# A change to a kernel

A Trainium2 kernel in raw Bass. Each change is traced through the code before it is run; then its result is given, and at the end why.

## The inputs

From the reference program:

~~~python
D_MODEL = 1024
BATCH = 1
SEQ = 512
DEPTH = 1
D_MIX = D_MODEL
D_PLE = 256
DA = D_MIX // 2
HA = 4
DA_V = DA // HA
DA_QK = DA_V // 2
DB = D_MIX - DA
HB = 16
DB_H = DB // HB
D_IN = 3 * DA + 3 * DB
GRID_W = 64
WIN_R = 8
WIN_C = 16
Q_COLS = 16
K_COLS = 32
ROPE_THETA = 10000.0
EPS = 1e-6
Q_BLOCK = 128
NEG = -1e30
N_GROUPS = 4
EXPERTS_PER_GROUP = 8
N_EXPERTS = N_GROUPS * EXPERTS_PER_GROUP
TOP_K = 2
D_EXPERT = 512
MOE_BLOCK = 128
DEPTH_2 = 2
CTX_LEN = 256
NORM_EPS = 1e-6
N_MIXERS = 2
GQA_HEADS = 16
GQA_KV_HEADS = 4
GQA_GROUP = GQA_HEADS // GQA_KV_HEADS
GQA_HEAD_DIM = 64
GQA_WIDTH = GQA_HEADS * GQA_HEAD_DIM
GQA_KV_WIDTH = GQA_KV_HEADS * GQA_HEAD_DIM
GQA_IN_COLS = 2 * GQA_KV_WIDTH + 2 * GQA_WIDTH
GQA_CTX_COLS = 2 * GQA_KV_WIDTH
MLA_HEADS = 16
MLA_NOPE = 64
MLA_ROPE = 32
MLA_V = 64
MLA_Q_LORA = 384
MLA_KV_LORA = 256
MLA_WIDTH = MLA_HEADS * MLA_V
MLA_CTX_COLS = MLA_KV_LORA + MLA_ROPE
MLA_IN_COLS = MLA_CTX_COLS + MLA_Q_LORA + MLA_WIDTH
def setup_inputs(seed=0):
    out = dict(first_inputs(seed))
    for name, value in second_inputs(seed + 1).items():
        if name != "x":
            out[name + "_2"] = value
    return out
def setup_inputs(seed=0):
    import zlib
    import numpy as np
    out = dict(_drawn_inputs(seed))
    spreads = {}
    factors = {'g_qa': 3.269,
     'g_ka': 3.58,
     'lam_k2': 8.0,
     'g_qb': 8.0,
     'g_kb': 8.0,
     'rpb': 2.919,
     'g_plg': 8.0,
     'g_ple': 6.802,
     'ctx_2': 7.205,
     'c_ctx_2': 2.834,
     'l0_b_mod_2': 8.0,
     'l0_norm_2': 8.0,
     'l0_q_norm_2': 8.0,
     'l0_k_norm_2': 8.0,
     'l1_b_mod_2': 8.0,
     'l1_norm_2': 8.0,
     'l1_kv_a_norm_2': 8.0,
     'l1_q_a_norm_2': 8.0,
     'l1_w_q_b_2': 4.831,
     'l1_q_norm_2': 8.0,
     'l1_k_nope_norm_2': 8.0,
     'l1_k_rope_norm_2': 8.0}
    for name, (base, spread) in spreads.items():
        noise = np.random.default_rng([zlib.crc32(name.encode()), seed]).standard_normal(out[name].shape)
        drawn = base * np.exp(spread * noise) if base else spread * noise
        out[name] = __import__('jax').numpy.asarray(drawn.astype(out[name].dtype))
    for name, factor in factors.items():
        out[name] = (out[name] * factor).astype(out[name].dtype)
    return out
~~~

## The kernel

This version passes the check below. Parts that the changes do not touch are left out, as marked.

~~~python
import math
from contextlib import ExitStack, contextmanager
import numpy as np
import concourse.bass as bass
import concourse.mybir as mybir
from concourse.alu_op_type import AluOpType as ALU
F32 = mybir.dt.float32
I32 = mybir.dt.int32
ACT = mybir.ActivationFunctionType
AX = mybir.AxisListType
ds = bass.ds
P = 128
D = 1024
DK = D // P
GRID_W, ROWS, CB = 64, 8, 16
SEQ, CTX = 512, 256
XT, CT = SEQ // P, CTX // P
AT = XT + CT
# ... lines 19 to 22 left out
N_GROUPS, PER_GROUP, D_EXPERT = 4, 8, 512
N_EXPERTS = N_GROUPS * PER_GROUP
CAP = 64
MAX_BLOCKS = 2 * SEQ // CAP + N_EXPERTS
# ... lines 27 to 61 left out
def constants():
# ... lines 63 to 67 left out
    fields = dict(
        ident=np.eye(P, dtype=np.float32),
        ones=np.ones((P, P), np.float32),
        before=np.triu(np.ones((P, P), np.float32), 1),
# ... lines 72 to 79 left out
        block_no=np.tile(np.arange(MAX_BLOCKS, dtype=np.float32), (P, 1)),
# ... lines 81 to 86 left out
def slot_ids():
    tok = np.arange(XT)[None, :] * P + np.arange(P)[:, None]
    out = np.zeros((P, 2, XT, 2), np.int32)
    for s in range(2):
        out[:, s, :, 0] = 2 * tok
        out[:, s, :, 1] = 2 * (s * SEQ + tok)
    return out.reshape(P, -1)
def half_ids():
    h = np.zeros((P, 2), np.int32)
    h[P // 2:] = 1
    return h
# ... lines 98 to 126 left out
def stage(nc, name, start=0, software_dma=(), **sems):
    made = {k: [nc.alloc_semaphore(f"{name}_{k}{'' if n is None else i}") for i in range(n or 1)]
            for k, n in sems.items()}
    every = [x for got in made.values() for x in got]
    if start:
        for k, got in made.items():
            for x in got:
                if k not in software_dma:
                    nc.gpsimd.sem_inc(x, start)
    with nc.Block() as block:
        yield block, {k: got if sems[k] else got[0] for k, got in made.items()}
    nc.clear_and_free_semaphores(every)
    nc.all_engine_barrier(sem_only=True)
class Chain:
    def __init__(self, eng, sem, base=0):
        self.eng, self.sem, self.base, self.n = eng, sem, base, 0
# ... lines 143 to 156 left out
    chain(dve.scalar_tensor_tensor(out=v, in0=root, scalar=0.5, in1=v, op0=ALU.mult, op1=ALU.add))
# ... lines 158 to 160 left out
def norm_transpose(nc, name, m, src, K, T, gain, shift, out, spill=None):
    W = K * P
# ... lines 163 to 165 left out
    with ExitStack() as c:
        sb = lambda n, s: c.enter_context(nc.sbuf_tensor(f"{name}_{n}", s, F32))
        squares, xn = sb("squares", [P, W]), sb("xn", [P, 2, W])
# ... lines 169 to 171 left out
        with stage(nc, name, start=1, act_chain=None, dve_chain=None, sd_done=2, rs_done=2, xn_done=2,
                   turned=2, out_done=2, spilled=2) as (block, s):
            @block.scalar
            def _(act):
                def body(i):
                    chain = Chain(act, s["act_chain"], 1 + 2 * i)
                    for p in range(2):
# ... lines 179 to 181 left out
                        act.activation(sd[:, p:p + 1], ss[:, p:p + 1], ACT.Sqrt, bias=m["eps"],
                                       scale=1.0 / W).then_inc(s["sd_done"][p], 1)
# ... lines 184 to 186 left out
            def _(dve):
                def body(i):
# ... lines 189 to 200 left out
                    for p in range(2):
# ... lines 202 to 207 left out
                        else:
                            chain(dve.tensor_tensor(o, v, of_tile(gain, t), ALU.mult))
                            dve.tensor_tensor(o, o, of_tile(shift, t), ALU.add).then_inc(s["out_done"][p], 1)
# ... lines 211 to 221 left out
            if spill is not None:
                @block.sync
                def _(sp):
                    def body(i):
                        for p in range(2):
                            sp.wait_ge(s["xn_done"][p], 1 + i + 1)
                            sp.dma_start(spill[ds(2 * i + p, 1)].rearrange("a p d -> p (a d)"), xn[:, p, :]).then_inc(s["spilled"][p], 16)
# ... lines 229 to 231 left out
def dense(nc, name, lhs, KT, T, w, n_chunks, width, emit, both=True, col0=0, links=0):
    pairs, NB, H = n_chunks // 2, 4, T // 2
    with ExitStack() as c:
        wb = c.enter_context(nc.sbuf_tensor(f"{name}_w", [P, 2, KT, width], F32))
        tmp = c.enter_context(nc.sbuf_tensor(f"{name}_tmp", [P, 2, width], F32))
        ps = c.enter_context(nc.psum_tensor(f"{name}_ps", [P, NB, 512], F32))
        with stage(nc, name, start=1, loaded=2, mm=NB, ev=NB, dve_chain=None, act_chain=None) as (block, s):
# ... lines 239 to 243 left out
            def _(sp):
                def load(i, cp):
                    sp.dma_start(wb[:, cp], src[:, :, ds(col0 + (2 * i + cp) * width, width)]).then_inc(s["loaded"][cp], 16)
# ... lines 247 to 274 left out
            def emptying(eng, is_act, sem):
                units = [u for u in range(2 * T) if not both or u % 2 == is_act]
                def body(i, cps):
                    chain = Chain(eng, sem, 1 + i * (len(units) * links))
                    for u in units:
# ... lines 280 to 282 left out
                        eng.wait_ge(s["mm"][b], 1 + i * H + u // NB + 1)
                        emit(eng, is_act, u % T, 2 * i + u // T, ps[:, b, 0:width], tmp[:, is_act], chain).then_inc(s["ev"][b], 1)
                        if links:
                            eng.wait_ge(s["ev"][b], 1 + i * H + u // NB + 1)
# ... lines 287 to 294 left out
def dense_t(nc, name, act_t, KT, tokens, w, col0, n_chunks, emit):
    pieces = [(a, min(512, tokens - a)) for a in range(0, tokens, 512)]
    NB, CW = 4, 512
    with ExitStack() as c:
        wb = c.enter_context(nc.sbuf_tensor(f"{name}_w", [P, 2, KT, CW], F32))
        ps = c.enter_context(nc.psum_tensor(f"{name}_ps", [P, NB, 512], F32))
        with stage(nc, name, start=1, loaded=2, mm=NB, ev=NB) as (block, s):
# ... lines 302 to 305 left out
            def _(sp):
                for cc in range(n_chunks):
# ... lines 308 to 310 left out
                    sp.dma_start(wb[:, cc % 2], src[:, :, col0 + cc * CW:col0 + (cc + 1) * CW]).then_inc(s["loaded"][cc % 2], 16)
# ... lines 312 to 326 left out
def head_norms(nc, name, m, T, jobs):
    J = len(jobs)
    with ExitStack() as c:
        sb = lambda n, s: c.enter_context(nc.sbuf_tensor(f"{name}_{n}", s, F32))
# ... lines 331 to 333 left out
        with stage(nc, name, start=1, squared=None, summed=None, rooted=None, scaled=None, turned=None, done=None, dve_chain=None) as (block, s):
            @block.scalar
            def _(act):
                def body(t):
# ... lines 338 to 340 left out
                    for j, (x, H, d, _, _) in enumerate(jobs):
                        act.wait_ge(s["summed"], 1 + t * J + j + 1)
                        act.wait_ge(s["scaled"], 1 + t * J)
                        act.activation(st[j][:, 1, :], st[j][:, 0, :], ACT.Sqrt, bias=m["eps"], scale=1.0 / d).then_inc(s["rooted"], 1)
                loop(act, T, body)
            @block.vector
            def _(dve):
                def body(t):
                    chain = Chain(dve, s["dve_chain"], 1 + t * (5 * J + sum(1 for q in jobs if q[4])))
                    for j in range(J):
                        dve.wait_ge(s["squared"], 1 + t * J + j + 1)
                        dve.wait_ge(s["rooted"], 1 + t * J)
                        dve.tensor_reduce(st[j][:, 0, :], sq[j][:], AX.X, ALU.add).then_inc(s["summed"], 1)
                    for j, (x, H, d, cos, rot) in enumerate(jobs):
                        dve.wait_ge(s["rooted"], 1 + t * J + j + 1)
                        chain(inverse_root(dve, chain, st[j][:, 0, :], st[j][:, 1, :], d, st[j][:, 3, :], st[j][:, 2, :]))
                        dve.tensor_tensor(x(t), x(t), st[j][:, 2, :].unsqueeze(2).to_broadcast([P, H, d]), ALU.mult).then_inc(s["scaled"], 1)
                    turns = 0
                    for j, (x, H, d, cos, rot) in enumerate(jobs):
# ... lines 360 to 364 left out
                        if rot:
# ... lines 366 to 368 left out
                            dve.tensor_tensor(xr, xr, tw[j][:], ALU.add).then_inc(s["done"], 1)
                        else:
                            dve.tensor_tensor(x(t), x(t), cc, ALU.mult).then_inc(s["done"], 1)
                loop(dve, T, body)
            @block.gpsimd
            def _(pool):
                def body(t):
                    for j, (x, H, d, cos, rot) in enumerate(jobs):
# ... lines 377 to 380 left out
                        pool.wait_ge(s["done"], 1 + t * J)
# ... lines 382 to 390 left out
def attention(nc, name, m, pairs, U, nh, dv, q_src, k_src, v_src, out, gate=None, split=False,
              stage_k=(True, True), combine=None, bias=None, tiles=XT, ktiles=XT):
    NU = len(U)
    R = split or P
    NS = nh if split else 1
    KT = ktiles
    heads = 1 if combine is not None else nh
    W = 1024 if KT > 4 else 512
# ... lines 399 to 401 left out
        cut = [list(range(lo, hi))] if n <= 3 and bias is not None else [list(range(lo, lo + (n + 1) // 2)), list(range(lo + (n + 1) // 2, hi))]
        pieces.append([x for x in cut])
    order = [(p, u, i) for p in range(2) for u in range(NU) for i in range(nh)]
# ... lines 405 to 410 left out
    with ExitStack() as c:
        sb = lambda n, s: c.enter_context(nc.sbuf_tensor(f"{name}_{n}", s, F32))
# ... lines 413 to 418 left out
        S = c.enter_context(nc.psum_tensor(f"{name}_S", [P, 4, 512], F32))
# ... lines 420 to 429 left out
        with stage(nc, name, start=1, staged=2, vstaged=2, zeroed=None, tq=None, tk=None, eq=None, ek=None, scored=4,
# ... lines 431 to 441 left out
            def _(pool):
                if not split:
                    pool.memset(kT[:], 0.0).then_inc(s["zeroed"], 1)
                def body(i):
# ... lines 446 to 460 left out
                    for p in range(2):
                        for u, (t, lo, hi) in enumerate(U):
                            b, before = par(p, u)
                            for x in range(nh):
# ... lines 465 to 468 left out
                                pool.tensor_tensor(w, w, rc[:, b, x:x + 1].to_broadcast([P, (hi - lo) * P]), ALU.mult).then_inc(s["weighted"][x], 1)
                loop(pool, pairs, body)
            @block.sync
            def _(sp):
# ... lines 473 to 484 left out
                def refill(i):
                    for p in range(2):
                        sp.wait_ge(s["tq"], 1 + 2 * i + p + 1)
                        sp.sem_inc(s["reload"], 1)
                        sp.wait_ge(s["tk"], 1 + sum(stage_k) * i + sum(stage_k[:p + 1]))
                        sp.sem_inc(s["reload"], 1)
                        for b in range(2):
                            sp.wait_ge(s["pv"][b], 1 + i * NU + sum(1 for y in range((p + 1) * NU) if y % 2 == b))
                            sp.sem_inc(s["reload"], 1)
                        if bias is not None:
                            sp.wait_ge(s["em_done"][p], 1 + i + 1)
                        sp.sem_inc(s["reload"], 1)
# ... lines 497 to 580 left out
            def empty_weights(eng, act, i, p, u, x):
                b, before = par(p, u)
                for n, kts in enumerate(pieces[u]):
# ... lines 584 to 586 left out
                    eng.wait_ge(s["turned"][bank], 1 + i * per_bank + use + 1)
                    eng.wait_ge(s["pv"][b], 1 + i * NU + before)
                    copy(nc, eng, act, pT[:, b, x, kts[0]:kts[-1] + 1, :],
                         Tp[:, bank, 0:len(kts) * P].rearrange("p (k q) -> p k q", q=P)).then_inc(s["emptied"][bank], 1)
            def highest(dve, i, p, u, x):
# ... lines 592 to 595 left out
                if bias is None:
                    dve.wait_ge(s["exped"][x], 1 + count(i, p, u))
                    dve.tensor_reduce(nm[:, b, x:x + 1], scores_of(x, lo, n), AX.X, ALU.max, negate=True).then_inc(s["maxed"][x], 1)
                else:
# ... lines 600 to 606 left out
                    dve.tensor_tensor(w, scores_of(x, 0, n).rearrange("p (d r k) -> p d r k", r=WIN_R, k=CB),
                                      EM[:, p, x, at:at + n], ALU.add).then_inc(s["maxed"][x], 1)
                    dve.wait_ge(s["maxed"][x], 1 + count(i, p, u) + 1)
                    dve.tensor_reduce(nm[:, b, x:x + 1], pr[:, b, x, 0:n * P], AX.X, ALU.max, negate=True).then_inc(s["lowered"][x], 1)
            def invert(dve, i, p, u, x, chain):
                b, before = par(p, u)
                dve.wait_ge(s["exped"][x], 1 + count(i, p, u) + 1)
                if combine is not None and x == 1:
                    chain(dve.reciprocal(rc[:, b, 1:2], sm[:, b, 1:2]))
                    dve.tensor_scalar(rc[:, b, 1:2], rc[:, b, 1:2], combine, None, ALU.mult).then_inc(s["inverted"][1], 1)
# ... lines 617 to 619 left out
            def _(dve):
                def body(i):
                    chain = Chain(dve, s["dve_chain"], 1 + i * 2 * NU)
                    for p in range(2):
# ... lines 624 to 633 left out
                        for u in range(NU):
                            if combine is not None:
# ... lines 636 to 639 left out
                                w0, w1 = pr[:, b, 0, 0:(hi - lo) * P], pr[:, b, 1, 0:(hi - lo) * P]
                                dve.scalar_tensor_tensor(out=w0, in0=w0, scalar=rc[:, b, 0:1], in1=w1, op0=ALU.mult,
                                                         op1=ALU.add).then_inc(s["weighted"][0], 1)
# ... lines 643 to 697 left out
def bias_table(nc, name, m, rpb, table):
# ... lines 699 to 701 left out
    with ExitStack() as c:
        pad = c.enter_context(nc.sbuf_tensor(f"{name}_pad", [P, 2, wide], F32))
        with stage(nc, name, zero=None, loaded=None, stored=None) as (block, s):
# ... lines 705 to 708 left out
            def _(sp):
# ... lines 710 to 712 left out
                for cc in range(CB):
                    sp.dma_start(table[cc].rearrange("(a h) (r c) -> (h r) a c", a=2, c=3 * CB),
                                 pad[0:q, :, CB - 1 - cc:CB - 1 - cc + 3 * CB]).then_inc(s["stored"], 16)
                sp.wait_ge(s["stored"], 16 * CB)
def scale_tables(nc, name, jobs):
    with stage(nc, name, chain=None) as (block, s):
# ... lines 719 to 734 left out
def modulation(nc, name, m, w, b_cols, b_gate, norm, gain, shift, gate, conds):
    NC = 3 * D // 512
    with ExitStack() as c:
        sb = lambda n, s: c.enter_context(nc.sbuf_tensor(f"{name}_{n}", s, F32))
        wb = sb("w", [P, 2, DK, 1024])
        sc = sb("silu", [P, DK, 2])
# ... lines 741 to 745 left out
        with stage(nc, name, loaded=2, silu=None, mm=None, zeroed=None, rows_done=None, turned=None,
# ... lines 747 to 749 left out
            def _(sp):
                sp.dma_start(bg[:], b_gate).then_inc(s["bg"], 16)
                for x in range(3):
                    if x == 2:
                        sp.wait_ge(s["mm"], 1)
                    sp.dma_start(wb[:, x % 2], src[:, :, x * 1024:(x + 1) * 1024]).then_inc(s["loaded"][x % 2], 16)
            @block.scalar
            def _(act):
                act.activation(sc[:], m["cond"].rearrange("p (k c) -> p k c", c=2), ACT.Silu).then_inc(s["silu"], 1)
            @block.tensor
            def _(pe):
                pe.wait_ge(s["silu"], 1)
# ... lines 762 to 779 left out
            def _(dve):
# ... lines 781 to 790 left out
                for t in range(AT):
                    x = 0 if t < XT else 1
                    for half in range(2):
# ... lines 794 to 797 left out
                        chain(dve.tensor_tensor(g, cols[:, :, 32 * (2 + half) + x], bb, ALU.add))
                        chain(dve.scalar_tensor_tensor(out=g, in0=g, scalar=1.0, in1=norm[:, half * 4:half * 4 + 4], op0=ALU.add, op1=ALU.mult))
                dve.wait_ge(s["spread"], 1)
                dve.wait_ge(s["bg"], 16)
                for j in range(2):
                    for x in range(conds):
                        chain(dve.tensor_tensor(gate[:, x, j * 512:(j + 1) * 512], pg[:, 2 * j + x, :], bg[:, j * 512:(j + 1) * 512], ALU.add))
def first_of(dve, chain, out, x, top, prio, best, n):
    shape = list(x.shape)
    chain(dve.tensor_tensor(out, x, top.unsqueeze(2).to_broadcast(shape), ALU.is_equal))
# ... lines 808 to 814 stand in the diff
        wr, L = sb("wr", [P, DK, NL]), sb("L", [P, XT, NL])
        top_g, best, sum_g = sb("top_g", [P, XT]), sb("best", [P, XT]), sb("sum_g", [P, XT])
        G, z = sb("G", [P, XT, N_GROUPS]), sb("z", [P, XT, N_GROUPS])
        picked = sb("picked", [P, XT, N_GROUPS, PER_GROUP])
        el = sb("el", [P, XT, PER_GROUP])
        E = sb("E", [P, 2, XT, PER_GROUP])
        top_e = sb("top_e", [P, 2, XT])
        ratio, wt = sb("ratio", [P, XT]), sb("wt", [P, 2, XT])
        O = sb("O", [P, 2, XT, N_GROUPS, PER_GROUP])
        A = sb("A", [P, XT, N_EXPERTS])
# ... lines 825 to 828 left out
        cnt, nb, upto, start, one = (sb(x, [P, N_EXPERTS]) for x in ("cnt", "nb", "upto", "start", "one"))
        cmp, be = sb("cmp", [P, MAX_BLOCKS, N_EXPERTS]), sb("be", [P, MAX_BLOCKS])
        pl = c.enter_context(nc.psum_tensor(f"{name}_pl", [P, XT, P], F32))
        pk = c.enter_context(nc.psum_tensor(f"{name}_pk", [P, 8, N_EXPERTS], F32))
        with stage(nc, name, loaded=None, logits=None, chosen=None, ranked=None, chain=None, low=None, exped=None,
                   init=None, table=None, put=None) as (block, s):
            @block.sync
            def _(sp):
                sp.dma_start(slots, slots_init).then_inc(s["init"], 16)
                sp.dma_start(wr[:], w_router.rearrange("(k p) n -> p k n", p=P)).then_inc(s["loaded"], 16)
                sp.dma_start(ids[:].rearrange("p a b c -> p (a b c)"), slot_ids_dram).then_inc(s["loaded"], 16)
# ... lines 840 to 859 left out
            def _(dve):
# ... lines 861 to 865 left out
                dve.tensor_tensor(z[:], LG, top_g[:].unsqueeze(2).to_broadcast([P, XT, N_GROUPS]), ALU.subtract).then_inc(s["low"], 1)
# ... lines 867 to 879 left out
                dve.tensor_tensor(A[:], flat(O[:, 0]), flat(O[:, 1]), ALU.add).then_inc(s["chosen"], 1)
# ... lines 881 to 896 left out
                chain(dve.tensor_tensor_scan(upto[:], one[:], nb[:], 0.0, ALU.mult, ALU.add))
                chain(dve.tensor_tensor(start[:], upto[:], nb[:], ALU.subtract))
                chain(dve.tensor_scalar(start[:], start[:], float(CAP), None, ALU.mult))
                chain(dve.tensor_tensor(pos[:], pk[:, 0:XT, :], start[:].unsqueeze(1).to_broadcast([P, XT, N_EXPERTS]), ALU.add))
                for x in range(2):
                    chain(dve.tensor_tensor(A[:], flat(O[:, x]), pos[:], ALU.mult))
                    chain(dve.tensor_reduce(dest[:, x], A[:], AX.X, ALU.add))
                chain(dve.tensor_copy(dest_i[:], dest[:]))
                chain(dve.tensor_tensor(cmp[:], upto[:].unsqueeze(1).to_broadcast([P, MAX_BLOCKS, N_EXPERTS]),
                                        m["block_no"].unsqueeze(2).to_broadcast([P, MAX_BLOCKS, N_EXPERTS]), ALU.is_le))
# ... lines 907 to 913 stand in the diff
                pool.wait_ge(s["table"], 1)
                for n in range(2 * XT):
# ... lines 916 to 1041 stand in the diff
        with stage(nc, name, loaded=2, chain=None) as (block, s):
            @block.sync
            def _(sp):
                for x in range(2):
                    sp.dma_start(y[:, x], ys[x * SEQ:(x + 1) * SEQ, :].rearrange("(t p) d -> p t d", p=P)).then_inc(s["loaded"][x], 16)
            @block.vector
            def _(dve):
                chain = Chain(dve, s["chain"])
# ... lines 1050 to 1052 left out
def load(nc, name, pairs):
    with stage(nc, name, sp_in=None, act_in=None) as (block, s):
        @block.sync
        def _(sp):
            for out, in_ in pairs[0::2]:
                sp.dma_start(out, in_).then_inc(s["sp_in"], 16)
            sp.wait_ge(s["sp_in"], 16 * len(pairs[0::2]))
        if len(pairs) > 1:
            @block.scalar
            def _(act):
                for out, in_ in pairs[1::2]:
                    act.dma_start(out, in_).then_inc(s["act_in"], 16)
                act.wait_ge(s["act_in"], 16 * len(pairs[1::2]))
def lambda_scalar(nc, name, m, neg_lam):
    with ExitStack() as c:
        prod = c.enter_context(nc.sbuf_tensor(f"{name}_prod", [P, 2, 64], F32))
        dots = c.enter_context(nc.sbuf_tensor(f"{name}_dots", [P, 2], F32))
        with stage(nc, name, chain=None, dots=None, exped=None) as (block, s):
            v = m["lam"].rearrange("p (a b d) -> p a b d", a=2, b=2)
            @block.vector
            def _(dve):
                chain = Chain(dve, s["chain"])
                chain(dve.tensor_tensor(prod[:], v[:, :, 0], v[:, :, 1], ALU.mult))
                dve.tensor_reduce(dots[:], prod[:], AX.X, ALU.add).then_inc(s["dots"], 1)
# ... lines 1077 to 1083 left out
def sub_norm(nc, name, m, o, heads):
    with ExitStack() as c:
        sb = lambda n, s: c.enter_context(nc.sbuf_tensor(f"{name}_{n}", s, F32))
# ... lines 1087 to 1089 left out
        with stage(nc, name, sq=None, summed=None, rooted=None, chain=None) as (block, s):
            @block.scalar
            def _(act):
                for h in range(heads):
                    act.activation(sq[:, h], o[:, h], ACT.Square).then_inc(s["sq"], 1)
                for h in range(heads):
                    act.wait_ge(s["summed"], h + 1)
                    act.activation(root[:, h], ps[:, h], ACT.Sqrt, bias=m["eps"], scale=1.0 / P).then_inc(s["rooted"], 1)
# ... lines 1098 to 1110 left out
def add_side(nc, name, m, g_ple, y, gate, h):
    with ExitStack() as c:
        sb = lambda n, s: c.enter_context(nc.sbuf_tensor(f"{name}_{n}", s, F32))
        sq, st, wide = sb("sq", [P, D]), sb("st", [P, 4, XT]), sb("g", [P, D])
        with stage(nc, name, chain=None, act_chain=None, rooted=None, loaded=None) as (block, s):
# ... lines 1116 to 1119 left out
            def _(act):
# ... lines 1121 to 1123 left out
                act.activation(st[:, 1], st[:, 0], ACT.Sqrt, bias=m["eps"], scale=1.0 / D).then_inc(s["rooted"], 1)
# ... lines 1125 to 1146 left out
def build(nc, A, prm_at, const_at, stop=None, dbg=None):
    with ExitStack() as top:
        def sb(c, name, shape, dt=F32):
            return c.enter_context(nc.sbuf_tensor(name, shape, dt))
        prm = sb(top, "params", [P, sum(n for _, n in prm_at.values())])
        cst = sb(top, "consts", [P, sum(n for _, n in const_at.values())])
        m = {k: prm[:, a:a + n] for k, (a, n) in prm_at.items()}
        m.update({k: cst[:, a:a + n] for k, (a, n) in const_at.items()})
        hx = sb(top, "residual", [P, AT, D])
# ... lines 1156 to 1162 stand in the diff
            if stop == key:
                load(nc, "dbg", [(dbg, ap)])
                return True
        load(nc, "load", [(prm[:], A["params"]), (cst[:], A["consts"]),
                          (hx[:, 0:XT], rows(A["x"])), (hx[:, XT:AT], rows(A["ctx"]))])
        if debug("load", hx[:, 0:XT]): return
        with ExitStack() as c:
            oT = sb(c, "mix_out", [P, DK, SEQ])
            with ExitStack() as cc:
                proj = sb(cc, "mix_proj", [P, XT, 3 * D])
                bias_table(nc, "rpb", m, A["rpb"], table)
                with ExitStack() as ca:
                    aT = sb(ca, "mix_in", [P, DK, SEQ])
# ... lines 1176 to 1201 left out
                attention(nc, "diff", m, 2, [(t, 0, XT) for t in range(XT)], 2, P, group(0), group(512), group(1024),
                          lambda i, p: oT[:, ds(2 * i + p, 1), :].rearrange("p a t -> p (a t)"), combine=neg_lam[:])
                sub_norm(nc, "subn", m, oT[:, 0:4], 4)
                if debug("diff", oT[:, 0:4]): return
                attention(nc, "near", m, 2, [(t, max(t - 1, 0), min(t + 2, XT)) for t in range(XT)], 4, NA_D,
                          group(1536), group(2048), group(2560),
                          lambda i, p: oT[:, ds(4 + 2 * i + p, 1), :].rearrange("p a t -> p (a t)"), bias=table)
                if debug("near", oT[:, 4:8]): return
# ... lines 1210 to 1222 stand in the diff
            side, sg = sb(c, "side", [P, XT, D]), sb(c, "side_gate", [P, XT, D])
            with ExitStack() as cc:
                pT = sb(cc, "side_in", [P, 2, SEQ])
                load(nc, "load_p", [(pT[:], A["p_t"].rearrange("(k p) t -> p k t", p=P))])
                dense(nc, "side_w", tokens_of(pT), 2, XT, A["w_ple"], 2, 512, store_to(nc, side, 512))
                aT = sb(cc, "plg_in", [P, DK, SEQ])
                norm_transpose(nc, "plg_norm", m, lambda t: hx[:, ds(t, 1), :].rearrange("p a d -> p (a d)"), DK, XT, m["g_plg"], None, aT)
                sg_raw = lambda eng, is_act, t, cidx, ps, tmp, chain: copy(nc, eng, is_act, sg[:, t, ds(cidx * 512, 512)], ps)
                dense(nc, "plg_w", tokens_of(aT), DK, XT, A["w_plg"], 2, 512, sg_raw)
            with stage(nc, "sigm", done=None) as (block, s):
                @block.scalar
                def _(act):
                    for t in range(XT):
                        act.activation(sg[:, t], sg[:, t], ACT.Sigmoid).then_inc(s["done"], 1)
            add_side(nc, "side_add", m, A["g_ple"], side, sg[:], hx)
        if debug("h3", hx[:, 0:XT]): return
        with ExitStack() as c:
# ... lines 1240 to 1242 left out
            with ExitStack() as cc:
                proj = sb(cc, "l0_proj", [P, AT, 1536])
                with ExitStack() as ca:
                    aT = sb(ca, "l0_in", [P, DK, AT * P])
# ... lines 1247 to 1270 left out
        with ExitStack() as c:
# ... lines 1272 to 1274 left out
            with ExitStack() as cc:
                latent, q_low = sb(cc, "l1_latent", [P, AT, 288]), sb(cc, "l1_q_low", [P, XT, 384])
                with ExitStack() as ca:
                    aT = sb(ca, "l1_in", [P, DK, AT * P])
# ... lines 1279 to 1313 left out
            dense(nc, "l1_o", tokens_of(gT), DK, XT, A["l1_w_out"], 2, 512, add_gated(hx, gate), both=False, links=1)
        load(nc, "store", [(rows(A["out"]), hx[:, 0:XT])])
def arrays(a):
    order = token_order()
    f = lambda k: np.ascontiguousarray(np.asarray(a[k]))
    prm_at, prm = parameters(a)
    const_at, cst = constants()
    init = slot_table()
    ins = dict(
# ... lines 1323 to 1329 stand in the diff
        l1_w_out=f("l1_w_out_2"),
    )
    return {k: np.ascontiguousarray(v) for k, v in ins.items()}, prm_at, const_at
def kernel(**inputs):
    import concourse.bacc as bacc
    from concourse.bass_utils import run_bass_kernel_spmd
    ins, prm_at, const_at = arrays(inputs)
    nc = bacc.Bacc("TRN2", target_bir_lowering=False, num_devices=1)
    A = {k: nc.dram_tensor(f"in_{k}", v.shape, mybir.dt.from_np(v.dtype), kind="ExternalInput").ap() for k, v in ins.items()}
    A["out"] = nc.dram_tensor("out", (SEQ, D), F32, kind="ExternalOutput").ap()
    build(nc, A, prm_at, const_at)
    r = run_bass_kernel_spmd(nc, [{f"in_{k}": v for k, v in ins.items()}], core_ids=[0])
    got = np.asarray(r.results[0]["out"])
# ... lines 1343 to 1345 left out
~~~

## The check

Each version is built for the chip and then run in the instruction-level simulator with its race detector on. The run must end, and the outputs must be finite and agree with the reference within bounds. A version can fail by a data race, a semaphore race, a deadlock, NaN or inf, wrong values, a read of memory that it has not written, or a refusal by the build. The simulator fills memory that was never written with NaN and refuses most reads of bytes that still belong to an earlier tile.

## Change 1, to the kernel above

~~~diff
--- before.py
+++ after.py
@@ -808,7 +808,7 @@
     chain(dve.tensor_tensor(out, out, prio.unsqueeze(1).to_broadcast(shape), ALU.mult))
     chain(dve.tensor_reduce(best, out, AX.X, ALU.max))
     chain(dve.tensor_tensor(out, out, best.unsqueeze(2).to_broadcast(shape), ALU.is_equal))
-def route(nc, name, m, act_t, w_router, slots_init, slot_ids_dram, slots, block_expert, n_blocks):
+def route(nc, name, m, act_t, w_router, slots_init, slot_ids_dram, slots, block_expert, n_pairs):
     NL = N_GROUPS + N_EXPERTS
     with ExitStack() as c:
         sb = lambda n, s, dt=F32: c.enter_context(nc.sbuf_tensor(f"{name}_{n}", s, dt))
@@ -907,7 +907,11 @@
                 chain(dve.tensor_reduce(be[:], cmp[:], AX.X, ALU.add))
                 chain(dve.tensor_scalar(be[:], be[:], float(N_EXPERTS - 1), None, ALU.min))
                 chain(dve.tensor_copy(block_expert, be[0:1, :]))
-                dve.tensor_copy(n_blocks, upto[0:1, N_EXPERTS - 1:N_EXPERTS]).then_inc(s["table"], 1)
+                even = m["block_no"].rearrange("p (i a) -> p i a", a=2)[:, :, 0]
+                total = upto[:, N_EXPERTS - 1:N_EXPERTS]
+                chain(dve.tensor_tensor(be[:, 0:MAX_BLOCKS // 2], even, total.to_broadcast([P, MAX_BLOCKS // 2]), ALU.is_lt))
+                chain(dve.tensor_reduce(total, be[:, 0:MAX_BLOCKS // 2], AX.X, ALU.add))
+                dve.tensor_copy(n_pairs, total[0:1]).then_inc(s["table"], 1)
             @block.gpsimd
             def _(pool):
                 pool.wait_ge(s["init"], 16)
@@ -916,126 +920,143 @@
                     pool.indirect_dma_start(out=slots, out_offset=bass.IndirectOffsetOnAxis(ap=dest_i[:, n // XT, n % XT:n % XT + 1], axis=0),
                                             in_=rows[:, n // XT, n % XT, :], in_offset=None).then_inc(s["put"], 16)
                     pool.wait_ge(s["put"], 16 * (n + 1))
-def expert_blocks(nc, name, m, block_expert, n_blocks, slots, halves, xn, w1, w3, w2, ys):
+def expert_blocks(nc, name, m, block_expert, n_pairs, slots, halves, xn, w1, w3, w2, ys):
     H2 = D_EXPERT // 2
     FK = D_EXPERT // P
+    FIRST = 2
+    TB = MAX_BLOCKS + 2
     with ExitStack() as c:
         sb = lambda n, s, dt=F32: c.enter_context(nc.sbuf_tensor(f"{name}_{n}", s, dt))
-        w1b, w3b, w2b = sb("w1", [P, DK, D_EXPERT]), sb("w3", [P, DK, D_EXPERT]), sb("w2", [P, FK, D])
-        meta, index = sb("meta", [P, 4], I32), sb("index", [P, 2], I32)
-        out_index, weight = sb("out_index", [P, 1], I32), sb("weight", [P, 1])
-        xg, xT = sb("xg", [P, D // 2]), sb("xT", [P, 4, P])
-        sact, hid, hT, yb = sb("silu", [P, H2]), sb("hid", [P, H2]), sb("hT", [P, 2, P]), sb("y", [P, D // 2])
-        hv = sb("halves", [P, 2], I32)
+        w1b, w3b, w2b = sb("w1", [P, 2, DK, D_EXPERT]), sb("w3", [P, 2, DK, D_EXPERT]), sb("w2", [P, 2, FK, D])
+        meta, index = sb("meta", [P, TB, 4], I32), sb("index", [P, 2, TB], I32)
+        xg, xT = sb("xg", [P, 2, D // 2]), sb("xT", [P, 4, P])
+        sact, hid, hT, yb = sb("silu", [P, H2]), sb("hid", [P, H2]), sb("hT", [P, 2, P]), sb("y", [P, 2, D // 2])
+        hv, current = sb("halves", [P, 2], I32), sb("current", [P, 2, 2], I32)
         bank = lambda n: c.enter_context(nc.psum_tensor(f"{name}_{n}", [P, 512], F32))
         px, p1, p3, ph, py = bank("px"), bank("p1"), bank("p3"), bank("ph"), bank("py")
         x_rows = xn.rearrange("t (a d) -> (t a) d", a=2)
         y_rows = ys.rearrange("t (a d) -> (t a) d", a=2)
-        with stage(nc, name, start=1, software_dma=("hv", "meta", "got", "put"),
-                   hv=None, w1=None, w3=None, w2=None, meta=None, idx=None, got=None, x_turned=None, x_in=None,
-                   h1=None, h3=None, silu=None, hid=None, h_turned=None, h_in=None, y=None, y_out=None, cur=None, gather_go=None, scatter_go=None, copy_go=None,
-                   put=None, stored=None) as (block, s):
-            trips = lambda eng: eng.value_load(n_blocks, min_val=1, max_val=MAX_BLOCKS)
+        with stage(nc, name, start=FIRST, software_dma=("got", "put"), halves=None, w1=2, w3=2, w2=2, idx=None,
+                   got=2, x_turned=None, x_in=None, h1=None, h3=None, silu=None, hid=None, h_turned=None,
+                   h_in=None, y=None, y_out=None, current=None, go=None, put=2) as (block, s):
+            trips = lambda eng: eng.value_load(n_pairs, min_val=1, max_val=MAX_BLOCKS // 2)
             @block.sync
             def _(sp):
-                with sp.Fori(0, trips(sp)) as b:
-                    e = sp.value_load(block_expert[:, ds(b, 1)], min_val=0, max_val=N_EXPERTS - 1)
-                    sp.wait_ge(s["h1"], 1 + b)
-                    sp.dma_start(w1b[:], w1[ds(e, 1)].rearrange("a (k p) n -> p (a k) n", p=P)).then_inc(s["w1"], 16)
-                    sp.wait_ge(s["h3"], 1 + b)
-                    sp.dma_start(w3b[:], w3[ds(e, 1)].rearrange("a (k p) n -> p (a k) n", p=P)).then_inc(s["w3"], 16)
-                    sp.wait_ge(s["y"], 1 + b)
-                    sp.dma_start(w2b[:], w2[ds(e, 1)].rearrange("a (k p) n -> p (a k) n", p=P)).then_inc(s["w2"], 16)
+                sp.dma_start(hv[:], halves).then_inc(s["halves"], 16)
+                with sp.Fori(0, trips(sp)) as i:
+                    for p in range(2):
+                        e = sp.value_load(block_expert[:, ds(2 * i + p, 1)], min_val=0, max_val=N_EXPERTS - 1)
+                        for w, wb, got, done in ((w1, w1b, "w1", "h1"), (w3, w3b, "w3", "h3"), (w2, w2b, "w2", "y")):
+                            sp.wait_ge(s[done], FIRST + 2 * i + p - 1)
+                            sp.dma_start(wb[:, p], w[ds(e, 1)].rearrange("a (k p) n -> p (a k) n", p=P)).then_inc(s[got][p], 16)
             @block.gpsimd
             def _(pool):
-                def fetch(b):
-                    for h in range(2):
-                        pool.dma_start(meta[h * CAP:(h + 1) * CAP, :], slots[ds(b * CAP, CAP), :]).then_inc(s["meta"], 16)
-                    pool.wait_ge(s["meta"], 32 * b + 32)
-                    pool.tensor_tensor(index[:], meta[:, 0:2], hv[:], ALU.add).then_inc(s["idx"], 1)
-                    pool.wait_ge(s["idx"], 1 + b + 1)
-                    pool.wait_ge(s["x_turned"], 1 + b)
-                    pool.sem_inc(s["gather_go"], 1)
-                    pool.indirect_dma_start(out=xg[:], out_offset=None, in_=x_rows,
-                                            in_offset=bass.IndirectOffsetOnAxis(ap=index[:, 0:1], axis=0)).then_inc(s["got"], 16)
-                pool.dma_start(hv[:], halves).then_inc(s["hv"], 16)
-                pool.wait_ge(s["hv"], 16)
-                fetch(0)
-                with pool.Fori(0, trips(pool)) as b:
-                    pool.wait_ge(s["y_out"], 1 + b)
-                    pool.sem_inc(s["copy_go"], 1)
-                    pool.tensor_copy(out_index[:], index[:, 1:2]).then_inc(s["cur"], 1)
-                    pool.tensor_copy(weight[:], meta[:].bitcast(F32)[:, 2:3]).then_inc(s["cur"], 1)
-                    pool.wait_ge(s["cur"], 1 + 2 * b + 2)
-                    pool.wait_ge(s["got"], 16 * b + 16)
-                    fetch(b + 1)
-                    pool.wait_ge(s["y_out"], 1 + b + 1)
-                    pool.sem_inc(s["scatter_go"], 1)
-                    pool.indirect_dma_start(out=y_rows, out_offset=bass.IndirectOffsetOnAxis(ap=out_index[:], axis=0),
-                                            in_=yb[:], in_offset=None).then_inc(s["put"], 16)
-                    pool.wait_ge(s["put"], 16 * b + 16)
-                    pool.sem_inc(s["stored"], 1)
-                pool.wait_ge(s["got"], 16)
+                def indices(which, p, b):
+                    pool.tensor_copy(current[:, which, p:p + 1], index[:, which, ds(b, 1)]).then_inc(s["current"], 1)
+                def gather(p):
+                    pool.indirect_dma_start(out=xg[:, p, :], out_offset=None, in_=x_rows,
+                                            in_offset=bass.IndirectOffsetOnAxis(ap=current[:, 0, p:p + 1], axis=0)).then_inc(s["got"][p], 16)
+                for h in range(2):
+                    pool.dma_start(meta[h * CAP:(h + 1) * CAP], slots.rearrange("(b s) f -> s b f", s=CAP)).then_inc(s["put"][h], 16)
+                pool.wait_ge(s["put"][0], 16)
+                pool.wait_ge(s["put"][1], 16)
+                pool.wait_ge(s["halves"], FIRST + 16)
+                pool.tensor_tensor(index[:], meta[:, :, 0:2].rearrange("p b a -> p a b"), hv[:].unsqueeze(2).to_broadcast([P, 2, TB]), ALU.add).then_inc(s["idx"], 1)
+                pool.wait_ge(s["idx"], FIRST + 1)
+                for p in range(2):
+                    indices(0, p, p)
+                    pool.wait_ge(s["current"], FIRST + p + 1)
+                    gather(p)
+                with pool.Fori(0, trips(pool)) as i:
+                    for p in range(2):
+                        pool.wait_ge(s["x_turned"], FIRST + 2 * i + p + 1)
+                        pool.sem_inc(s["go"], 1)
+                        pool.wait_ge(s["got"][p], 16 * i + 16)
+                        pool.sem_inc(s["go"], 1)
+                        pool.wait_ge(s["put"][p], 16 * i + 16)
+                        pool.sem_inc(s["go"], 1)
+                        indices(0, p, 2 * i + p + 2)
+                        indices(1, p, 2 * i + p)
+                        pool.wait_ge(s["current"], FIRST + 2 + 4 * i + 2 * p + 2)
+                        pool.sem_inc(s["go"], 1)
+                        gather(p)
+                        pool.wait_ge(s["y_out"], FIRST + 2 * i + p + 1)
+                        pool.sem_inc(s["go"], 1)
+                        pool.indirect_dma_start(out=y_rows, out_offset=bass.IndirectOffsetOnAxis(ap=current[:, 1, p:p + 1], axis=0),
+                                                in_=yb[:, p, :], in_offset=None).then_inc(s["put"][p], 16)
+                pairs = trips(pool)
+                for p in range(2):
+                    pool.wait_ge(s["got"][p], 16 * pairs + 16)
+                    pool.sem_inc(s["go"], 1)
+                    pool.wait_ge(s["put"][p], 16 * pairs + 16)
+                    pool.sem_inc(s["go"], 1)
             @block.tensor
             def _(pe):
-                def turn_x(b):
-                    pe.wait_ge(s["got"], 16 * b + 16)
+                def turn_x(p, i):
+                    pe.wait_ge(s["got"][p], 16 * i + 16)
                     for j in range(4):
-                        last = pe.transpose(px[:, j * P:(j + 1) * P], xg[:, j * P:(j + 1) * P], m["ident"])
+                        last = pe.transpose(px[:, j * P:(j + 1) * P], xg[:, p, j * P:(j + 1) * P], m["ident"])
                     last.then_inc(s["x_turned"], 1)
-                turn_x(0)
-                with pe.Fori(0, trips(pe)) as b:
-                    pe.wait_ge(s["x_in"], 1 + b + 1)
-                    for got, wb, out, done, used in ((s["w1"], w1b, p1, s["h1"], s["silu"]), (s["w3"], w3b, p3, s["h3"], s["hid"])):
-                        pe.wait_ge(got, 1 + 16 * b + 16)
-                        pe.wait_ge(used, 1 + b)
-                        for k in range(DK):
-                            x = xT[:, k % 4, (k // 4) * CAP:(k // 4 + 1) * CAP]
+                turn_x(0, 0)
+                with pe.Fori(0, trips(pe)) as i:
+                    for p in range(2):
+                        b = 2 * i + p
+                        pe.wait_ge(s["x_in"], FIRST + b + 1)
+                        for got, wb, out, done, used in (("w1", w1b, p1, "h1", "silu"), ("w3", w3b, p3, "h3", "hid")):
+                            pe.wait_ge(s[got][p], FIRST + 16 * i + 16)
+                            pe.wait_ge(s[used], FIRST + b)
+                            for k in range(DK):
+                                x = xT[:, k % 4, (k // 4) * CAP:(k // 4 + 1) * CAP]
+                                for h in range(2):
+                                    last = pe.matmul(out[h * CAP:(h + 1) * CAP, 0:H2], x, wb[:, p, k, h * H2:(h + 1) * H2],
+                                                     start=(k == 0), stop=(k == DK - 1))
+                            last.then_inc(s[done], 1)
+                        turn_x(1 - p, i + p)
+                        pe.wait_ge(s["hid"], FIRST + b + 1)
+                        for j in range(2):
+                            last = pe.transpose(ph[:, j * P:(j + 1) * P], hid[:, j * P:(j + 1) * P], m["ident"])
+                        last.then_inc(s["h_turned"], 1)
+                        pe.wait_ge(s["w2"][p], FIRST + 16 * i + 16)
+                        pe.wait_ge(s["h_in"], FIRST + b + 1)
+                        pe.wait_ge(s["y_out"], FIRST + b)
+                        for f in range(FK):
+                            x = hT[:, f % 2, (f // 2) * CAP:(f // 2 + 1) * CAP]
                             for h in range(2):
-                                last = pe.matmul(out[h * CAP:(h + 1) * CAP, 0:H2], x, wb[:, k, h * H2:(h + 1) * H2],
-                                                 start=(k == 0), stop=(k == DK - 1))
-                        last.then_inc(done, 1)
-                    turn_x(b + 1)
-                    pe.wait_ge(s["hid"], 1 + b + 1)
-                    for j in range(2):
-                        last = pe.transpose(ph[:, j * P:(j + 1) * P], hid[:, j * P:(j + 1) * P], m["ident"])
-                    last.then_inc(s["h_turned"], 1)
-                    pe.wait_ge(s["w2"], 1 + 16 * b + 16)
-                    pe.wait_ge(s["h_in"], 1 + b + 1)
-                    pe.wait_ge(s["y_out"], 1 + b)
-                    for f in range(FK):
-                        x = hT[:, f % 2, (f // 2) * CAP:(f // 2 + 1) * CAP]
-                        for h in range(2):
-                            last = pe.matmul(py[h * CAP:(h + 1) * CAP, :], x, w2b[:, f, h * 512:(h + 1) * 512],
-                                             start=(f == 0), stop=(f == FK - 1))
-                    last.then_inc(s["y"], 1)
+                                last = pe.matmul(py[h * CAP:(h + 1) * CAP, :], x, w2b[:, p, f, h * 512:(h + 1) * 512],
+                                                 start=(f == 0), stop=(f == FK - 1))
+                        last.then_inc(s["y"], 1)
             @block.scalar
             def _(act):
-                with act.Fori(0, trips(act)) as b:
-                    act.wait_ge(s["h1"], 1 + b + 1)
-                    act.wait_ge(s["hid"], 1 + b)
-                    act.activation(sact[:], p1[:, 0:H2], ACT.Silu).then_inc(s["silu"], 1)
-                    act.wait_ge(s["y"], 1 + b + 1)
-                    act.wait_ge(s["cur"], 1 + 2 * b + 2)
-                    act.wait_ge(s["stored"], 1 + b)
-                    act.activation(yb[:], py[:], ACT.Copy, scale=weight[:, 0:1]).then_inc(s["y_out"], 1)
+                with act.Fori(0, trips(act)) as i:
+                    for p in range(2):
+                        b = 2 * i + p
+                        act.wait_ge(s["h1"], FIRST + b + 1)
+                        act.wait_ge(s["hid"], FIRST + b)
+                        act.activation(sact[:], p1[:, 0:H2], ACT.Silu).then_inc(s["silu"], 1)
+                        act.wait_ge(s["y"], FIRST + b + 1)
+                        act.wait_ge(s["put"][p], 16 * i + 16)
+                        act.activation(yb[:, p, :], py[:], ACT.Copy,
+                                       scale=meta[:].bitcast(F32)[:, ds(b, 1), 2]).then_inc(s["y_out"], 1)
             @block.vector
             def _(dve):
                 gain = m["g_ffn"].rearrange("p (h j) -> p j h", h=2).unsqueeze(3).to_broadcast([P, 4, 2, CAP])
                 def take_x(b):
-                    dve.wait_ge(s["x_turned"], 1 + b + 1)
+                    dve.wait_ge(s["x_turned"], FIRST + b + 1)
+                    dve.wait_ge(s["h3"], FIRST + b)
                     dve.tensor_tensor(xT[:].rearrange("p j (h q) -> p j h q", h=2),
                                       px[:].rearrange("p (j h q) -> p j h q", j=4, h=2), gain, ALU.mult).then_inc(s["x_in"], 1)
                 take_x(0)
-                with dve.Fori(0, trips(dve)) as b:
-                    dve.wait_ge(s["silu"], 1 + b + 1)
-                    dve.wait_ge(s["h3"], 1 + b + 1)
-                    dve.wait_ge(s["h_turned"], 1 + b)
-                    dve.tensor_tensor(hid[:], p3[:, 0:H2], sact[:], ALU.mult).then_inc(s["hid"], 1)
-                    take_x(b + 1)
-                    dve.wait_ge(s["h_turned"], 1 + b + 1)
-                    dve.wait_ge(s["y"], 1 + b)
-                    dve.tensor_copy(hT[:].rearrange("p j q -> p (j q)"), ph[:, 0:2 * P]).then_inc(s["h_in"], 1)
+                with dve.Fori(0, trips(dve)) as i:
+                    for p in range(2):
+                        b = 2 * i + p
+                        dve.wait_ge(s["silu"], FIRST + b + 1)
+                        dve.wait_ge(s["h3"], FIRST + b + 1)
+                        dve.wait_ge(s["h_turned"], FIRST + b)
+                        dve.tensor_tensor(hid[:], p3[:, 0:H2], sact[:], ALU.mult).then_inc(s["hid"], 1)
+                        take_x(b + 1)
+                        dve.wait_ge(s["h_turned"], FIRST + b + 1)
+                        dve.wait_ge(s["y"], FIRST + b)
+                        dve.tensor_copy(hT[:].rearrange("p j q -> p (j q)"), ph[:, 0:2 * P]).then_inc(s["h_in"], 1)
 def add_experts(nc, name, ys, h):
     with ExitStack() as c:
         y = c.enter_context(nc.sbuf_tensor(f"{name}_y", [P, 2, XT, D], F32))
@@ -1156,7 +1177,7 @@
         rows = lambda v: v.rearrange("(t p) d -> p t d", p=P)
         tiles = lambda v, w: v.rearrange("p (t w) -> p t w", w=w)
         table = nc.dram_tensor("bias_rows", [CB, NA_HEADS, (2 * WIN_R - 1) * 3 * CB], F32).ap()
-        slots = nc.dram_tensor("slots", [(MAX_BLOCKS + 1) * CAP, 4], I32).ap()
+        slots = nc.dram_tensor("slots", [(MAX_BLOCKS + 2) * CAP, 4], I32).ap()
         xn = nc.dram_tensor("expert_in", [SEQ, D], F32).ap()
         ys = nc.dram_tensor("expert_out", [2 * SEQ + CAP, D], F32).ap()
         def debug(key, ap):
@@ -1210,13 +1231,13 @@
             dense(nc, "mix_out_w", tokens_of(oT), DK, XT, A["w_out"], 2, 512, add_to(hx), both=False)
         if debug("h1", hx[:, 0:XT]): return
         with ExitStack() as c:
-            block_expert, n_blocks = sb(c, "block_expert", [P, MAX_BLOCKS], I32), sb(c, "n_blocks", [P, 1], I32)
+            block_expert, n_pairs = sb(c, "block_expert", [P, MAX_BLOCKS], I32), sb(c, "n_pairs", [P, 1], I32)
             with ExitStack() as cc:
                 aT = sb(cc, "ffn_in", [P, DK, SEQ])
                 norm_transpose(nc, "ffn_norm", m, lambda t: hx[:, ds(t, 1), :].rearrange("p a d -> p (a d)"), DK, XT, m["g_ffn"], None, aT,
                                spill=xn.rearrange("(t p) d -> t p d", p=P))
-                route(nc, "route", m, aT, A["w_router"], A["slots_init"], A["slot_ids"], slots, block_expert[0:1, :], n_blocks[0:1, :])
-            expert_blocks(nc, "exp", m, block_expert[0:1, :], n_blocks[0:1, :], slots, A["halves"], xn, A["w1"], A["w3"], A["w2"], ys)
+                route(nc, "route", m, aT, A["w_router"], A["slots_init"], A["slot_ids"], slots, block_expert[0:1, :], n_pairs[0:1, :])
+            expert_blocks(nc, "exp", m, block_expert[0:1, :], n_pairs[0:1, :], slots, A["halves"], xn, A["w1"], A["w3"], A["w2"], ys)
         add_experts(nc, "moe_add", ys, hx)
         if debug("h2", hx[:, 0:XT]): return
         with ExitStack() as c:
@@ -1323,7 +1344,7 @@
         params=prm, consts=cst, x=f("x")[0][order], ctx=f("ctx_2")[0], p_t=f("p")[0, 0][order].T,
         rpb=f("rpb")[0], w_in=f("w_in")[0], w_out=f("w_out")[0],
         w_router=np.concatenate([f("w_rg")[0], f("w_re")[0]], 1),
-        slots_init=np.concatenate([init, init[:CAP]]), slot_ids=slot_ids(), halves=half_ids(),
+        slots_init=np.concatenate([init, init[:2 * CAP]]), slot_ids=slot_ids(), halves=half_ids(),
         **wide_parameters(a), w1=f("w1")[0], w3=f("w3")[0], w2=f("w2")[0], w_plg=f("w_plg")[0], w_ple=f("w_ple")[0],
         l0_w_mod=f("l0_w_mod_2"), l0_w_in=f("l0_w_in_2"), l0_w_out=f("l0_w_out_2"),
         l1_w_mod=f("l1_w_mod_2"), l1_w_in=f("l1_w_in_2"), l1_w_kv_b=f("l1_w_kv_b_2"), l1_w_q_b=f("l1_w_q_b_2"),
~~~

### Trace

1. The hunks in order.
 - `route` signature: `n_blocks` becomes `n_pairs`.
 - `route` DVE tail: `be[:, 0:24]` is reused for `even < total`, summed into `total` (a view of `upto[:, 31:32]`), and copied to `n_pairs`.
 - `expert_blocks`: weights get two slots; `meta` and `index` hold all TB = 50 blocks; `xg`, `yb`, `current` get two slots; semaphores start at FIRST = 2 except `got` and `put`; loops run over pairs.
 - `build`: `slots` grows to (MAX_BLOCKS + 2) * CAP rows, and the names change.
 - `arrays`: `slots_init` gains `init[:2 * CAP]`.

2. Constants. MAX_BLOCKS = 2*512/64 + 32 = 48, so `slots` has 50*64 = 3200 rows. `slots_init` has 48*64 + 128 = 3200 if `slot_table` gives 3072 rows. Its lines are left out, but the old concatenation with `init[:CAP]` matched 49*64, so 3072 is confirmed.

3. `route` tail. `block_no.rearrange("p (i a) -> p i a", a=2)[:, :, 0]` gives 0, 2, ..., 46, shape [P, 24]. With total = 5 the true entries are 0, 2, 4, so 3 pairs = ceil(5/2). Does overwriting `be` race with `tensor_copy(block_expert, be[0:1, :])`? That copy is wrapped in `chain`, as are the next two, and the old code placed an unchained final copy after it; `chain`'s body is left out, but its use on dependent neighbours shows it waits for each instruction. `upto` was read by `cmp`, also chained, and the reduce writes `total` after the compare that reads it has been chained. The final copy reads `total[0:1]`, f32 to I32, shape [1, 1], as before. `is_lt` output 1.0/0.0 matches the `is_le` use. `total.to_broadcast([P, 24])` from [P, 1] is the same form as `rc[:, b, x:x + 1].to_broadcast(...)`. Closed.

4. Odd totals. With total = 5, block 5 runs too. `block_expert` entry 5 counts `upto <= 5`, clamped to 31, within range. Its slots hold initial rows, whose destination rows fall in the CAP spare rows of `ys`, by the size `2 * SEQ + CAP`. The padding inside ordinary blocks already used those defaults. Total at most 47 or so gives at most 24 pairs, and entry 47 exists. Closed.

5. Space. Weights double: w1 and w3 are each 2*8*512*4 = 32768 B, w2 2*4*1024*4 = 32768 B; sum 98304 B. `meta` 800, `index` 400, `xg` 4096, `xT` 2048, `sact` 1024, `hid` 1024, `hT` 1024, `yb` 4096, small ones 24. Sum about 112.8 KB. Resident are `hx` 6*1024*4 = 24576 B, `params`, `consts`, and two small tables. Limit about 208 KiB = 212992 B; about 75 KB remains for params and consts. Those include `ident`, `ones`, `before` at 512 B each and others left out. The mix phase holds `oT` 16 KB, `proj` 4*3072*4 = 48 KB, and `aT` 16 KB, plus `dense` weights, on the same base, so nothing points to an overflow. PSUM stays at five banks.

6. Semaphore starts. `stage` does `sem_inc(x, 2)` on Pool for all names except `got` and `put`. `halves` is now loaded by SP, so its start of 2 with `wait_ge(FIRST + 16)` agrees. `w1[p]` waits FIRST + 16*i + 16: trip 0 needs 18, trip 1 needs 34. SP waits `h1 >= FIRST + 2i + p - 1`: for p=0, i=0 it needs 1, held at start; p=1 needs 2; i=1, p=0 needs 3, meaning block 0 is finished, the last user of slot 0. Good. Two in-flight loads per semaphore? Slot 0's next load waits for h1 after block 0, which waited for the first load. Good.

7. `put` prologue. `put[h]` gets 16 from the metadata DMA, waited at 16, so it begins the loop at 16. Scatter i raises it to 16*i + 32. In trip i, Pool waits `put[p] >= 16*i + 16`: i=0 gives 16 (met), i=1 gives 32 (scatter 0). ACT waits the same before writing `yb[:, p]`. Before trip 0 ACT needs `meta`: block 0 p=0 waits `put[0] >= 16`, covering rows 0 to 63 only; rows 64 to 127 come under `put[1]`. Is ACT ordered after `put[1]`? ACT waits `y`, which depends on `x_in`, `x_turned`, `got[0]`, and the gather, issued after Pool waited both `put`s. Closed through that path.

8. Metadata DMA shape. Destination `meta[h*64:(h+1)*64]` is [64, 50, 4], source `s b f` is [64, 50, 4]; dim 0 holds partitions. Is the route scatter finished? Pool waits `put` 16*(n+1) there, and the stage ends with a barrier. Descriptors: 64*50 = 3200 runs of 16 B per DMA, two of them on the Pool queue. The Trainium skill's hang page names too many descriptors for the SBUF carveout (16 KiB per partition) as a hang on complex patterns; with the DMA page's 16 partitions per ring that makes 256 KiB, or 16384 descriptors of 16 B. Two DMAs give 6400 per side, below that. Closed.

9. Pool index arithmetic. `index` [P, 2, 50] = `meta` permuted + `hv` broadcast, all I32, as before in form. It writes all 50 columns, and `meta` is fully written. `current` values: prologue 2 copies take it to 4; trip i, slot p adds two, so wait FIRST + 2 + 4i + 2p + 2: i=0,p=0 needs 6, and 2+2+2 = 6. i=0,p=1 needs 8. Exact. Prefetch column `2i + p + 2`: last pair i=23 p=1 reads 49, within 50.

10. Overwrite of `current`. `indices(0, p, ...)` rewrites the gather offsets after `got[p] >= 16i + 16`, so the former gather has ended; `indices(1, ...)` rewrites scatter offsets after `put[p] >= 16i + 16`, so the former scatter has ended. `gather(p)` overwrites `xg[:, p]` after `x_turned >= FIRST + 2i + p + 1`, block 2i+p's transposes done. Good.

11. PE. `turn_x(0, 0)`, then in p=0 `turn_x(1, i)` waits `got[1] >= 16i+16`; in p=1 `turn_x(0, i+1)` waits `got[0] >= 16i+32`, the gather issued in trip i p=0. Correct. Overwriting `px`: `x_in >= FIRST + b + 1` waited earlier in block b. Last: `turn_x(0, pairs)` uses the prefetched block; `got[1]` ends at 16*pairs+16 and Pool waits it.

12. Does `take_x(b + 1)` overwrite `xT` before the matmuls finish? The added `h3 >= FIRST + b + 1` covers block b's matmuls, and h3 matmuls follow h1's in program order.  `p1` reuse waits `silu`, `p3` waits `hid`, `py` waits `y_out >= FIRST + b`. `sact` waits `hid >= FIRST + b`. `hT` waits `y >= FIRST + b`. `ph` rewrite in block b+1 follows block b's `h_in` wait. All match.

13. Deadlock by order. Pool in (i, p=0) waits `x_turned` b+1, then `got`, `put`, issues the gather, and waits `y_out` for block b. PE block b does `turn_x(1, i)`, needing `got[1]`, issued in the prologue or in trip i-1. No cycle. After the scatter of (i,0), (i,1) waits `x_turned` 2i+2, which PE made in block 2i. Good.

14. Race-detector concern on waits that other increments could meet. `go` increments by Pool itself follow waits and seem to serve as markers. `put[p]` waited by ACT: scatter i+1 is issued after Pool waits `y_out`, which needs ACT past the wait. `got[p]`: gather for i+1 is issued after `x_turned` from PE past its wait. `w1[p]`'s next load follows `h1`, after PE's wait. `idx` has a single increment. `halves`: its start increment is on Pool and the DMA on SP, and Pool waits for `FIRST + 16`, the sum of both. Closed.

15. New ACT operand: `scale=meta[:].bitcast(F32)[:, ds(b, 1), 2]`, shape [P, 1], a per-partition pointer with a register offset. Earlier `weight[:, 0:1]` was static. The Trainium skill says scale may be a per-partition SBUF pointer operand; element alignment holds, since 16*b + 8 bytes. Integer indexing plus `ds` gives [P, 1]. Pool reads `index[:, which, ds(b, 1)]` likewise.

16. Remaining: in-place expressions `16 * pairs + 16` in a `wait_ge` use a loaded value, as `16 * i` does with the loop variable. `put` after the loop is 16*pairs + 16, exact. Semaphores are cleared after all DMAs are awaited: `w` loads are all consumed by PE.

17. Weighing: every count checked agrees, and each doubled buffer has a wait before reuse. The riskiest new access is ACT's read of all `meta` rows while directly waiting only on its own `put[p]`; Pool's two prologue waits before the gather close it. The dynamically offset scale operand is the residual doubt. The forecast is a pass.

Verdict before the run: it passes the check (chance of passing: 77 in 100).

### Result

The version failed with a data race.

~~~text
RaceCondition: Single-core race (core 0)
WRITE(expert_out) without proper synchronization with prior op WRITE(expert_out) that updates exp_put0 to 32, but this WRITE only waited on exp_put0 >= 16 since its last clear or decrement (34 increments before that are not counted). Both are SDMA packets (numbered per (queue, engine) ring, over the whole run, in the order their producers registered them): prior is packet #13 on SWDGE queue 0 (qPoolDynamic) engine 3; current is packet #15 on SWDGE queue 0 (qPoolDynamic) engine 3: same ring (engine 3), but no packet from #13 up to (not including) #15 carries DMB or WB, and a bit on the later pa [cut]
Prior Instruction I-4114 :  PL DMACopy out=[dt.float32@expert_out_set:[[512, 2176], [1, 512]]] in=[dt.float32@exp_y_set:[[1024, 128], [1, 512]], dt.int32@exp_current_set+2:[[4, 128], [1, 1]], R[Pool_last_index_4112]] queue=qPoolDynamic mode=Copy oob_is_err=True cce_op=AluOpType.bypass single_packet=False ant_dge_precooked=False  update:S[exp_put0]+=16
Current Instruction I-4146 :  PL DMACopy out=[dt.float32@expert_out_set:[[512, 2176], [1, 512]]] in=[dt.float32@exp_y_set+512:[[1024, 128], [1, 512]], dt.int32@exp_current_set+3:[[4, 128], [1, 1]], R[Pool_last_index_4144]] queue=qPoolDynamic mode=Copy oob_is_err=True cce_op=AluOpType.bypass single_packet=False ant_dge_precooked=False  update:S[exp_put1]+=16
~~~

## Trying a fix

The message pairs two scatters into `expert_out`. The prior one, I-4114, reads `current` at +2 and raises `exp_put0` to 32: slot 0, trip 0. The current one, I-4146, reads +3 and updates `exp_put1`: slot 1, same trip. Pool has waited only for `exp_put0 >= 16`, the metadata load. Slot 1's own `put[1] >= 16 * i + 16` says nothing of slot 0's scatter. The old loop waited on its single `put` after every scatter; splitting it into `put=2` lost that order. Unused slots of both blocks likely name the same spare rows of `ys`. Ring order does not order two writes. The message is cut after its ring remark. Each scatter needs its predecessor's full count, including slot 0's after slot 1 of the previous trip; waiting just before issue keeps both buffers and the prefetch.

~~~diff
--- before.py
+++ after.py
@@ -982,4 +982,6 @@
                         gather(p)
                         pool.wait_ge(s["y_out"], FIRST + 2 * i + p + 1)
+                        pool.sem_inc(s["go"], 1)
+                        pool.wait_ge(s["put"][1 - p], 16 * i + 16 * p + 16)
                         pool.sem_inc(s["go"], 1)
                         pool.indirect_dma_start(out=y_rows, out_offset=bass.IndirectOffsetOnAxis(ap=current[:, 1, p:p + 1], axis=0),
~~~

For p=0 the wait is `put[1] >= 16 * i + 16`: the metadata load in trip 0, later the previous trip's slot 1 scatter. For p=1 it is `put[0] >= 16 * i + 32`, this trip's slot 0 scatter. Both increments come from DMAs already issued, so no cycle arises, and no later increment can precede the wait. No space is added. The remaining risk is a fault further on that this early stop hid, such as the moving scale operand. Chance of passing: 84 in 100.

The patched version passed the check.

The run confirms that this cross-slot wait is what the check required; it went through to the end, though not on a chip. The patch cures the fault for the check. Each scatter now starts only after its predecessor has landed, so the two slots' scatters no longer overlap; the double buffers and the prefetched gather stay. That unused slots name the spare rows is a guess at `slot_table`, which is left out. No other printed place needs the same mend.

## Why change 1 failed

Two DMA writes that may touch the same bytes need a completion wait between them; the Trainium skill's DMA page says that sharing an engine or a queue does not order them. In the message the output pattern of each scatter, `[[512, 2176], [1, 512]]`, spans all of `expert_out`, and unused slots of both blocks likely name the same spare rows, so the two overlap there. Before the change, `pool.wait_ge(s["put"], 16 * b + 16)` stood straight after each scatter. On a chip the result is likely unharmed: `add_experts` reads only the first `2 * SEQ` rows, where each token and choice has its own destination.

On a chip. Only the checker objects to this; by the code and the pages no harm to the result on a chip follows (not run).

The trace in hindsight. Steps 7 and 10 are true of `yb` and `current`, the buffers they follow, but stop short. Step 10 says of `indices(1, p, ...)` that "the former scatter has ended"; that holds for the former scatter of the same slot. The one just before it in program order belongs to the other slot and counts on the other semaphore. Step 14 also looks at `put[p]` within one slot.

Step 17 goes wrong in its forecast of a pass. Its ground, that "each doubled buffer has a wait before reuse", leaves out `ys`, which was not doubled and which both slots write through `out=y_rows`. Step 4 had placed the padding rows in the shared spare rows, without asking whether two scatters could be in flight.

The diff showed it: it removes a wait after every scatter, and no step lists what that wait protected. The moving scale operand, the doubt left open by step 17, passed the check in the patched version.

To carry over. When one completion semaphore is split per slot, list each memory that both slots still write. Where a DMA write may touch bytes that an earlier DMA of the other slot writes, check that the earlier DMA is known to be complete, for instance because its full count has been waited for, directly or through another engine's wait; the count of the former same-slot DMA, issued before it, does not order them. DMA writes to disjoint bytes need no such wait, unless both are DMA transposes from different queues.
